# Hybrid block: gated linear attention, LRU, Strassen-type output projection

A Trainium2 kernel in Tile, and a series of changes to it. Each change is traced through the code, then its result is given.

The kernel runs GLA heads and LRU tiles over two halves of the prompt and spills their outputs to `mixd` in DRAM. Meanwhile `out_weights`, driven through the `pend` queue by `tick`, scales `w_out` by the gate and stores seven weight combinations per `f` in `wd`. The last phase multiplies in seven products per row pair: `seq` lists 16 pairs, 8 for each `f`, and operands and weights are split into a high and a low F32R part. Weights sit in slots `w0` to `w7`, operands in `a` slots handed out by `free`, raw combinations in `s` stages and results in `z` tiles. `work` lists what is traced after each product (g, k), and `in_order(True)` chains the instructions of each engine, SP included, in trace order.

## The inputs

The reference program's inputs, by name, type and shape:

~~~text
x_prompt: float32 [1, 2048, 1024]
x_sample: float32 [8, 1, 1024]
state_lru_h: float32 [1, 8, 1024]
state_lru_conv: float32 [1, 8, 3, 1024]
state_gla: float32 [1, 8, 4, 128, 256]
c_prompt: float32 [1, 1024]
c_sample: float32 [8, 1024]
g_norm: float32 [1, 1024]
w_ada: float32 [1, 1024, 3072]
b_ada: float32 [1, 3072]
w_in: float32 [1, 1024, 5136]
conv_w: float32 [1, 4, 1024]
conv_b: float32 [1, 1024]
w_gate_x: float32 [1, 8, 128, 128]
b_gate_x: float32 [1, 1024]
w_gate_a: float32 [1, 8, 128, 128]
b_gate_a: float32 [1, 1024]
lru_lambda: float32 [1, 1024]
w_gla_g2: float32 [1, 16, 512]
b_gla_g2: float32 [1, 512]
g_gla_norm: float32 [1, 4, 256]
w_out: float32 [1, 2048, 1024]
g_final: float32 [1024]
~~~

## The kernel

This version passes the check below. Parts that the changes do not touch are left out, as marked.

~~~python
import heapq
from contextlib import ExitStack, contextmanager
import concourse.bass as bass
import concourse.tile as tile
from concourse import mybir
from concourse._compat import with_exitstack
F32 = mybir.dt.float32
F32R = mybir.dt.float32r
I32 = mybir.dt.int32
AF = mybir.ActivationFunctionType
OP = mybir.AluOpType
P = 128
D = 1024
KT = D // P
T = 2048
TH = T // 2
NS = 8
H = 4
DK = 128
DV = 256
RANK = 16
EPS = 1e-6
# ... lines 23 to 25 left out
NROW = 46
KM = 16
PAD, PAD_XP = 16, 32
SEGS = (((0, 512), (512, 512)), ((0, 384), (384, 384), (768, 264)))
HEADS = (3, 0, 1, 2)
LRU_TILES = ((0,), (1, 2), (3, 4), (5, 6, 7))
CTS = (8, 0)
B11, T2, T1, B21, T3, B22, T4 = range(7)
A11, S2, S1, A12, S3, S4, A22 = range(7)
def dram(ap, off, pattern):
    return bass.AP(tensor=ap.tensor, offset=ap.offset + off, ap=pattern)
@with_exitstack
def hybrid_kernel(ctx, tc, i, o):
    nc = tc.nc
    V, S, G, PE, SP = nc.vector, nc.scalar, nc.gpsimd, nc.tensor, nc.sync
    const = ctx.enter_context(tc.tile_pool(name="const", bufs=1))
    dpool = ctx.enter_context(tc.tile_pool(name="dpool", bufs=1, space=bass.MemoryType.DRAM))
    psum = ctx.enter_context(tc.tile_pool(name="psum", bufs=1, space=bass.MemoryType.PSUM))
    def acc():
        return psum.tile([P, 512], F32, tag="acc", name="acc", bufs=4)
    def tps():
        return psum.tile([P, 512], F32, tag="tp", name="tp", bufs=2)
    mixd = dpool.tile([16, P, 16, P], F32, tag="mixd", name="mixd")
    gated = dpool.tile([P, 256], F32, tag="gated", name="gated")
    vsd = dpool.tile([H, NS, DV], F32, tag="vsd", name="vsd")
    wd = dpool.tile([2, 7, P, 4, 512], F32, tag="wd", name="wd")
    zd = dpool.tile([16, P, D], F32, tag="zd", name="zd")
    ident = const.tile([P, P], F32, name="ident")
    p1 = ExitStack()
    cp = p1.enter_context(tc.tile_pool(name="cp", bufs=1))
    hnp = p1.enter_context(tc.tile_pool(name="hnp", bufs=1))
    wp = p1.enter_context(tc.tile_pool(name="wp", bufs=2))
    xp = p1.enter_context(tc.tile_pool(name="xp", bufs=2))
    xp.tile([P, PAD_XP], F32, name="pad", bufs=1)
    jp = xp.tile([P, 512], I32, tag="f512", name="jp")[:, :P]
    G.iota(jp, pattern=[[1, P]], base=0, channel_multiplier=-1)
    V.tensor_scalar(ident, jp, 0.0, None, op0=OP.is_equal)
    stT = const.tile([P, KT, 20], F32, name="stT")
    mixs = const.tile([P, 16, NS], F32, name="mixs")
    sel4 = const.tile([P, NS], F32, name="sel4")
    sel2 = const.tile([P, 2, NS], F32, name="sel2")
# ... lines 67 to 69 left out
    mask = cp.tile([P, 1, P], F32, name="mask")
    V.tensor_scalar(mask[:, 0], jp, 0.0, None, op0=OP.is_ge)
    jc = cp.tile([P, 1], I32, name="jc")
    V.tensor_copy(jc, jp[:, 0:1])
    am = cp.tile([P, 4, P], F32, name="am")
    V.memset(am, 0.0)
    amh = cp.tile([P, 4, P], F32R, name="amh")
    aml = cp.tile([P, 4, P], F32R, name="aml")
    vecT = cp.tile([P, KT, NROW], F32, name="vecT")
    sc = cp.tile([P, KT, 32], F32, tag="sc", name="sc")
    V.memset(sc, 0.0)
    Gm = cp.tile([P, KT, 9], F32, name="Gm")
    Sh = cp.tile([P, KT, 9], F32, name="Sh")
    gsc = cp.tile([P, KT], F32, name="gsc")
    hbx = cp.tile([P, KT], F32, name="hbx")
    hba = cp.tile([P, KT], F32, name="hba")
    lc2 = cp.tile([P, KT], F32, name="lc2")
    lc4 = cp.tile([P, KT], F32, name="lc4")
    St = [cp.tile([P, DV], F32, name=f"S{h}") for h in range(H)]
    xac = cp.tile([P, KT, 3], F32, name="xac")
    hc = cp.tile([P, KT], F32, name="hc")
    g2s = cp.tile([P, H * DK], F32R, name="g2s")
# ... lines 92 to 94 left out
    def in_order(sp=False):
# ... lines 96 to 98 left out
        for x in list(traced):
            if id(x) in before or x.engine == SP.engine and not sp:
                continue
            if x.engine in last:
                tc.add_manual_dep(x, last[x.engine].name, mybir.DependencyInfo(
                    mybir.DependencyClass.NoSync, mybir.DependencyReason.DATA), reason="in_order")
            last[x.engine] = x
    def rsqrt(pool, out, ss, n, rows, scale):
        y = pool.tile([P, 16], F32, tag="rs_y", name="rs_y", bufs=1)[:rows, :n]
        t = pool.tile([P, 16], F32, tag="rs_t", name="rs_t", bufs=1)[:rows, :n]
        x = pool.tile([P, 16], F32, tag="rs_x", name="rs_x", bufs=1)[:rows, :n]
# ... lines 110 to 116 left out
    gls = hnp.tile([P, TH + NS], F32R, name="gls")
    for c in (0, 512, TH + NS - 512):
        S.copy(gls[:, c:c + 512], am)
    hnp.tile([P, PAD], F32, name="pad")
    hh = hnp.tile([P, KT, TH + 64], F32R, name="hh")
    hl = hnp.tile([P, KT, TH + 64], F32R, name="hl")
    def square_sum(pool, out, x, m, n, tag="f512"):
        junk = pool.tile([P, 1024], mybir.dt.bfloat16, tag=tag, name="junk", bufs=2)
        S.activation(junk[:m, :n], x, AF.Square, accum_out=out)
    def squares(pool, xt, m=P, tag="f512", ss=None, j0=0):
        if ss is None:
            ss = pool.tile([P, 4], F32, tag="ss", name="ss", bufs=2)
        for j, x in enumerate(xt, j0):
            square_sum(pool, ss[:m, j:j + 1], x[:m], m, D, tag)
        return ss
    def scales(pool, ss, n, m=P):
        rs = pool.tile([P, 4], F32, tag="rs", name="rs", bufs=2)
        rsqrt(pool, rs[:m, :n], ss[:m, :n], n, m, 1.0 / D)
        return rs
    def times(xt, rs, m=P, j0=0):
        for j, x in enumerate(xt, j0):
            V.tensor_scalar(x[:m], x[:m], rs[:m, j:j + 1], None, op0=OP.mult)
    def normalize(pool, xt, m=P, tag="f512"):
        times(xt, scales(pool, squares(pool, xt, m, tag), len(xt), m), m)
    def modulate(xt, g, kts):
        c = slice(g * 256, (g + 1) * 256)
        for k2 in range(kts[0], kts[1], 2):
            pt = tps().rearrange("p (k t) -> p k t", k=2)
            f = xp.tile([P, 2, 256], F32, tag="f512", name="hnf")
# ... lines 146 to 153 left out
    def turn(xt, k):
        pt = tps()
        for m, kt in enumerate(k):
            for j, x in enumerate(xt):
                PE.transpose(pt[:, (m * len(xt) + j) * P:(m * len(xt) + j + 1) * P], x[:, kt * P:(kt + 1) * P], ident)
        return pt
    def apply(pt, t0, k, m, low=True):
        c = slice(t0 * P, (t0 + m) * P)
        f = xp.tile([P, 512], F32, tag="f512", name="hnf")
# ... lines 163 to 169 left out
        def lower():
            V.tensor_tensor(l, f, h.bitcast(F32), op=OP.subtract)
# ... lines 172 to 174 left out
    def apply_first(pt, k, split):
        split(1)
        f = xp.tile([P, 512], F32, tag="f512", name="hnf").rearrange("p (k t) -> p k t", t=256)
# ... lines 178 to 184 left out
    def hn_load(g, now=True):
        xt = []
        for j in range(2):
            q = 2 * g + j
            if q in (0, 1, 7):
                x = xp.tile([P, TH + NS], F32, tag="xt", name="xt")[:, :D]
            elif q == 2:
                x = gp.tile([P, D], F32, tag="on", name="xo")
            else:
                x = gp.tile([P, D], F32, tag="vh" if q < 5 else "vl", name="xv", bufs=2)
# ... lines 195 to 200 left out
    fs = cp.tile([P, KT, NS], F32, name="fs")
    def modulate_samples(pool, xn):
        pt = tps()[:, :64].rearrange("p (k b) -> p k b", b=NS)
        for kt in range(KT):
            PE.transpose(pt[:, kt], xn[:NS, kt * P:(kt + 1) * P], ident[:NS, :NS])
        V.tensor_tensor(fs, pt, Gm[:, :, :NS], op=OP.mult)
        V.tensor_tensor(fs, fs, Sh[:, :, :NS], op=OP.add)
    def hn_sample():
        c = slice(TH, TH + NS)
        V.tensor_copy(hh[:, :, c], fs)
        V.tensor_tensor(hl[:, :, c], fs, hh[:, :, c].bitcast(F32), op=OP.subtract)
    parts = {}
    stores, splits, loads = [], [], []
    def weights(col, n, k0=0, nk=KT, samples=False, both=None, later=False, pieces=1):
        q = 48 if n == DV else 0
        c = slice(q, q + nk * n)
        if both is None:
            both = wp.tile([P, 2, 1088], F32R, tag="w", name="w", bufs=3)
# ... lines 219 to 221 left out
        if samples or not known:
            raw = wp.tile([P, 1088], F32, tag="wr", name="wr")[:, :nk * n].rearrange("p (k n) -> p k n", n=n)
# ... lines 224 to 235 left out
        else:
# ... lines 237 to 239 left out
            parts[col, k0] = dpool.tile([P, 2, nk * n], F32, tag=f"w{col}_{k0}", name="parts")
# ... lines 241 to 244 left out
    def split_parts(n=2):
        for _ in range(n):
            splits.pop(0)()
    def store_parts():
        while stores:
            SP.dma_start(*stores.pop(0))
    def value_weights(h, samples):
        n = DV + (RANK if h == HEADS[0] else 0)
        return [weights(V0 + h * DV, n, k0, 4, samples) for k0 in (0, 4)]
    drips = []
    def drip():
        if drips:
            drips.pop(0)()
# ... lines 258 to 265 left out
    def project_part(ps, w, kts):
        hi, lo, _ = w
        for kt in range(*kts):
            a, b = hh[:, kt, :512], hl[:, kt, :512]
            PE.matmul(ps, hi[:, kt], a, start=kt == 0, stop=False)
            PE.matmul(ps, hi[:, kt], b, start=False, stop=False)
            PE.matmul(ps, lo[:, kt], a, start=False, stop=kt == KT - 1)
# ... lines 273 to 287 left out
    st = stx.enter_context(tc.tile_pool(name="start", bufs=1))
    def x_pair(n):
        x = st.tile([P, 2, D], F32, tag=f"x{n}", name="x")
        return [x[:, 0], x[:, 1]]
    xt0 = x_pair(0) + x_pair(1)
    def load_x(t):
        SP.dma_start(xt0[t], i["x_prompt"][0, t * P:(t + 1) * P])
    crow = st.tile([P, D], F32, tag="crow", name="crow")[:9]
    rows = st.tile([NROW, D], F32, tag="rows", name="rows")
    g2r = st.tile([48, 512], F32, name="g2r")
    bsc = st.tile([P, KT], F32, name="bsc")
    def load_rows(q, rws):
        for r, n, w, src in rws:
            q.dma_start(rows[r:r + n, :w], src)
    def vectors(a, b, pv=None):
        pv = (tps() if pv is None else pv).rearrange("p (k r) -> p k r", r=64)
        for kt in range(KT):
            PE.transpose(pv[:, kt, :b], rows[:b, kt * P:(kt + 1) * P], ident[:b, :b])
        V.tensor_copy(vecT[:, :, a:b], pv[:, :, a:b])
    def constants():
# ... lines 308 to 310 left out
        la = st.tile([P, KT], F32, name="la")
        lb = st.tile([P, KT], F32, name="lb")
# ... lines 313 to 319 left out
    def rank_weights():
        g2h = st.tile([48, 512], F32R, name="g2h")
        ml = st.tile([P, 2], F32, name="ml")
# ... lines 323 to 330 left out
    with tc.tile_pool(name="ada", bufs=1, side="right") as ap:
        wa = []
        def load_ada(c, kts=(0, 4)):
            for kt in kts:
                for n in range(2):
                    w = ap.tile([P, 4, 256], F32, tag="wada", name="wada", bufs=8)
                    SP.dma_start(w, dram(i["w_ada"], kt * P * 3 * D + n * D + c * 256,
                                         [[3 * D, P], [P * 3 * D, 4], [1, 256]]))
                    wa.append(w)
# ... lines 340 to 358 left out
        xt45 = [xp.tile([P, TH + NS], F32, tag="xt", name="xt")[:, :D] for t in range(2)]
        for t in range(2):
            SP.dma_start(xt45[t], i["x_prompt"][0, (4 + t) * P:(5 + t) * P])
        wkq0.append(weights(Q0 + HEADS[0] * DK, DK, both=st.tile([P, 2, D], F32R, name="wq"), later=True))
# ... lines 363 to 372 left out
        pa = psum.tile([P, 4, P], F32, tag="kv", name="pa", bufs=1)
        pk0 = psum.tile([P, 512], F32, tag="o", name="pk0", bufs=1)
# ... lines 375 to 382 left out
        def ada_end(c, between=None):
            ar = st.tile([P, P], F32, tag="ar", name="ar", bufs=2)
# ... lines 385 to 433 left out
    xsr = st.tile([P, D], F32, tag="crow", name="xsr")
    SP.dma_start(xsr[:NS], i["x_sample"].rearrange("b s d -> (b s) d"))
    def first_head():
# ... lines 437 to 443 left out
            def lower():
                V.tensor_tensor(lo, ps[:, :DV], hi.bitcast(F32), op=OP.subtract)
# ... lines 446 to 450 left out
        def second(g, u, low=True):
            x = xt0[4 + 2 * g:6 + 2 * g]
            return apply(turn(x, (2 * u, 2 * u + 1)), 4 + 2 * g, (2 * u, 2 * u + 1), 2, low)
        def pair(a, kts):
            for kt in range(*kts):
                for tt in (a, a + 1):
                    if tt not in begun:
                        begun[tt] = acc()
                    value_mm(begun[tt][:, :n], slice(tt * P, (tt + 1) * P), wv0, n, (kt, kt + 1))
        with in_order():
# ... lines 461 to 476 left out
            vectors(4, NROW, psum.tile([P, 512], F32, tag="kv", name="pv", bufs=1))
# ... lines 478 to 481 left out
            def middle():
                second(0, 2)
                second(0, 3)
                d1.append(gla_decay(0, h, 0, True))
# ... lines 486 to 501 left out
        def rest():
            for f in ranks:
                f()
        return v, prep, rest
    gpx = ExitStack()
    gp = gpx.enter_context(tc.tile_pool(name="gp", bufs=1, side="right", reuse_waits="tile"))
    lp = hp = None
    hpx = ExitStack()
    def open_lp():
        nonlocal lp, hp
        stx.close()
        lp = p1.enter_context(tc.tile_pool(name="lp", bufs=1, reuse_waits="tile"))
        hp = hpx.enter_context(tc.tile_pool(name="hp", bufs=1, reuse_waits="tile"))
    def project(w, c0, n, mid=None):
        hi, lo, _ = w
        ps = acc()
        for kt in range(KT):
            a, b = hh[:, kt, c0:c0 + n], hl[:, kt, c0:c0 + n]
            PE.matmul(ps[:, :n], hi[:, kt], a, start=kt == 0, stop=False)
            PE.matmul(ps[:, :n], hi[:, kt], b, start=False, stop=False)
            PE.matmul(ps[:, :n], lo[:, kt], a, start=False, stop=kt == KT - 1)
            if mid and kt == 3:
                mid()
            if kt % 2:
                drip()
        return ps[:, :n]
    def spill(y, ct, half, c0, n):
        npr = min(n, TH - c0)
        t0 = (half * TH + c0) // P
        (G if half == 1 and ct in LRU_TILES[3][1:] else S).dma_start(
            mixd[t0:t0 + npr // P, :, ct].rearrange("t p c -> p t c"),
            y[:, :npr].rearrange("p (t c) -> p t c", c=P))
        if npr < n:
            V.tensor_copy(mixs[:, ct, :NS], y[:, npr:n])
    pend = []
    clock = [0, 0]
    glat = [0]
    def after(units, fn, gla=False):
        clock[1] += 1
        heapq.heappush(pend, (clock[0] + units, clock[1], fn, gla))
    def tick(units=1.0):
        clock[0] += units
        while pend and pend[0][0] <= clock[0]:
            e = heapq.heappop(pend)
            if e[3]:
                glat[0] = clock[0]
            e[2]()
    def flush():
        while pend:
            heapq.heappop(pend)[2]()
    def flush_gla():
        while any(e[3] for e in pend):
            e = min(e for e in pend if e[3])
            pend.remove(e)
            heapq.heapify(pend)
            e[2]()
    def ada_gate():
        pg = acc()
        def step(kt):
            ws = [xp.tile([P, TH + NS], F32, tag="xt", name="xt")[:, :D] for _ in range(2)]
            for n, w in enumerate(ws):
                SP.dma_start(w, i["w_ada"][0, (kt + n) * P:(kt + n + 1) * P, 2 * D:])
            def mm():
                for n in (1, 0):
                    for g in range(4):
                        PE.matmul(pg[32 * g:32 * g + 32, :256], sc[:, kt + n], ws[n][:, g * 256:(g + 1) * 256],
                                  start=kt == 0 and n == 1, stop=kt == KT - 2 and n == 0)
                if kt + 2 < KT:
                    step(kt + 2)
                else:
                    gr = xp.tile([P, 512], F32, tag="f512", name="gr")[:, :256]
                    S.copy(gr, pg[:, :256])
                    SP.dma_start(gated, gr)
                    after(4, out_weights)
            after(3, mm)
        step(0)
    halves = []
    def out_weights():
        def begin(q):
            g = hp.tile([P, 2, 256], F32, tag="g", name="g")
            bt = hp.tile([P, 2, 256], F32, tag="t", name="bt")
            SP.dma_start(g, dram(gated, (8 + 32 * q) * 256, [[0, P], [64 * 256, 2], [1, 256]]))
            SP.dma_start(bt, dram(i["b_ada"], 2 * D + q * 256, [[0, P], [512, 2], [1, 256]]))
            r = load(8 * q)
            def add():
                V.tensor_tensor(g, g, bt, op=OP.add)
                after(1, lambda: calm(lambda: step(8 * q, r, g)))
            after(4, add)
        def where(s):
            return s // 8, s // 4 % 2, s % 4
        def load(s):
            q, f, m = where(s)
            r = hp.tile([P, 2, 2, 256], F32, tag="r", name="r", bufs=2)
            for a in range(2):
                k = CTS[f] + 4 * a + m
                SP.dma_start(r[:, a], i["w_out"][0, k * P:(k + 1) * P].rearrange("p (b n) -> p b n", b=2)[:, :, q * 256:q * 256 + 256])
            return r
        def calm(f):
            if not halves and (any(e[3] for e in pend) or clock[0] < glat[0] + 1):
                after(0.5, lambda: calm(f))
            else:
                f()
        def step(s, r, g):
            for a in range(2):
                V.tensor_tensor(r[:, a], r[:, a], g, op=OP.mult)
            later = load(s + 1) if s % 8 < 7 else None
            after(1, lambda: calm(lambda: sums(s, r, g, later)))
        def sums(s, r, g, later):
            t = hp.tile([P, 3, 256], F32, tag="t", name="t")
            b11, b12, b21, b22 = r[:, 0, 0], r[:, 0, 1], r[:, 1, 0], r[:, 1, 1]
            V.tensor_tensor(t[:, 1], b22, b12, op=OP.subtract)
            V.tensor_tensor(b12, b12, b11, op=OP.subtract)
            V.tensor_tensor(t[:, 0], b22, b12, op=OP.subtract)
            V.tensor_tensor(t[:, 2], b21, t[:, 0], op=OP.subtract)
            def store():
                q, f, m = where(s)
                for x, ops in ((r[:, 0], (B11, T1)), (r[:, 1], (B21, B22)), (t, (T2, T3, T4))):
                    for n, k in enumerate(ops):
                        SP.dma_start(wd[f, k, :, m, q * 256:q * 256 + 256], x[:, n])
                if later is not None:
                    after(2.5, lambda: calm(lambda: step(s + 1, later, g)))
                elif q == 0:
                    after(1, lambda: begin(1))
            after(1, store)
        begin(0)
    def low_rank(src, r, t0, pool=None):
        m = r.stop - r.start
        g48 = (pool or gp).tile([P, 48], F32R, tag="g48", name="g48", bufs=4)
        V.tensor_copy(g48[r, :RANK], src)
        V.tensor_copy(g48[r, RANK:2 * RANK], src)
        V.tensor_tensor(g48[r, 2 * RANK:], src, g48[r, :RANK].bitcast(F32), op=OP.subtract)
        q = t0 // P % 4
        def turn48():
            if q == 0:
                pt48[0] = tps()
            PE.transpose(pt48[0][:48, q * P:q * P + m], g48[r].bitcast(F32), ident[r, r])
            if q == 3 or t0 == TH:
                V.tensor_copy(gls[:48, t0 - q * P:t0 + m], pt48[0][:48, :q * P + m])
        return turn48
    pt48 = [None]
    def sample_values(h, w, n):
        n4 = n // 4
        vs = gp.tile([P, DV], F32, tag="os", name="vs")
# ... lines 645 to 656 left out
        if n > DV:
            r = slice(96, 96 + NS)
            return low_rank(ps[r, DV - 3 * n4:n4], r, TH)
        return lambda: None
    def new_values():
        return [[gp.tile([P, 4, DV], F32R, tag=tag, name=tag, bufs=2) for _ in range(2)] for tag in ("vh", "vl")]
# ... lines 663 to 685 left out
    def decay(h, c0, n):
# ... lines 687 to 690 left out
        xb = gp.tile([P, 512], F32, tag="xb", name="xb", bufs=3)[:, :n]
        e = gp.tile([P, 512], F32, tag="e", name="e", bufs=2)[:, :n]
# ... lines 693 to 698 left out
    def gla_decay(half, h, s, begin=None, b=None):
# ... lines 700 to 707 left out
        if npr < n:
            smp = gp.tile([P, 3, NS], F32, tag="smp", name="smp")
# ... lines 710 to 713 left out
        f = gp.tile([P, 8], F32, tag="f", name="f", bufs=3)
# ... lines 715 to 718 left out
        mid = gp.tile([P, 4], F32, tag="mid", name="mid")
# ... lines 720 to 722 left out
        e2 = gp.tile([P, 512], F32, tag="e", name="e", bufs=2)
# ... lines 724 to 742 left out
    def gla_start(half, h, s, prep):
# ... lines 744 to 759 left out
        kT = [xp.tile([P, 512], F32R, tag="f512", name="kTh"), gp.tile([P, 512], F32R, tag="kTl", name="kTl")]
        S.copy(kT[0][:, :nch * P], pk[:, :nch * P])
        V.tensor_tensor(kT[1][:, :nch * P], pk[:, :nch * P], kT[0][:, :nch * P].bitcast(F32), op=OP.subtract)
        on = gp.tile([P, 4, DV], F32, tag="on", name="on")
        ss = gp.tile([P, 4], F32, tag="oss", name="oss")
# ... lines 765 to 767 left out
    def gla_chunk(half, h, s, c, prep, run, v):
# ... lines 769 to 772 left out
        pkv = psum.tile([P, 512], F32, tag="kv", name="pkv", bufs=1)[:, :DV]
# ... lines 774 to 778 left out
        po = psum.tile([P, 512], F32, tag="o", name="po", bufs=1)[:, :DV]
# ... lines 780 to 790 left out
    def gla_norm(nch, run):
        _, on, ss = run
        rs = gp.tile([P, 4], F32, tag="ors", name="ors")
        rsqrt(gp, rs[:, :nch], ss[:, :nch], nch, P, 1.0 / DV)
        for c in range(nch):
            V.tensor_scalar(on[:, c], on[:, c], rs[:, c:c + 1], None, op0=OP.mult)
    def sample_state(h, smp, b0, st, done):
        if b0 == 0:
            st[:] = [cp.tile([P, NS, 32], F32, tag="sc", name="qm"), gp.tile([P, DV], F32, tag="os", name="os")]
            V.memset(st[0], 0.0)
        qm = st[0]
        vb = xp.tile([P, 4, DV], F32, tag="xt", name="xt")
        SP.dma_start(vb, dram(vsd, (h * NS + b0) * DV, [[0, P], [DV, 4], [1, DV]]))
        s0 = xp.tile([P, 4, DV], F32, tag="xt", name="xt")
# ... lines 805 to 812 left out
    def sample_out(h, b0, st, s0, done):
        qm, os_ = st
        po = psum.tile([P, 512], F32, tag="o", name="po", bufs=1)[:, :DV]
# ... lines 816 to 822 left out
        ss = gp.tile([P, 4], F32, tag="oss2", name="oss2")
        rs = gp.tile([P, 4], F32, tag="ors2", name="ors2")
# ... lines 825 to 828 left out
    def silu2(w, c0, n):
        ps = project(w, c0, n)
        z = lp.tile([P, 512], F32, tag="zs", name="zs", bufs=4)[:, :n]
        S.activation(z, ps, AF.Tanh, scale=0.5)
        V.scalar_tensor_tensor(z, z, 1.0, ps, op0=OP.add, op1=OP.mult)
        return z
# ... lines 835 to 873 left out
        def finish(s):
            if (s, 1) not in zs or (s == 2 and os_[0] is None):
                after(1, lambda: finish(s), True)
                return
            gla_out(half, h, s, prep[s, "run"][1], os_[0] if s == 2 else None, [zs[s, 0], zs[s, 1]])
        def sample(smp, b0):
            sample_state(h, smp, b0, state, lambda: os_.__setitem__(0, state[1]))
# ... lines 881 to 912 left out
    def lru_units(half, last_a=None):
# ... lines 914 to 917 left out
        def t_(tag, dt=F32, extra=0):
            return lp.tile([P, TH + NS + extra], dt, tag=tag, name=tag)
# ... lines 920 to 976 left out
        def out(j, s, h, z):
            if not h:
                after(1, lambda: out(j, s, h, z))
                return
            c0, sn = SEGS[half][s]
            V.scalar_tensor_tensor(z, h[0][:, c0:c0 + sn], 0.5, z, op0=OP.mult, op1=OP.mult)
            spill(z, j, half, c0, sn)
        class Tile:
            pass
        def xa_load(j):
# ... lines 987 to 989 left out
            wg = lp.tile([P, 2, 2, P], F32R, tag="wg", name="wg", bufs=2)
# ... lines 991 to 994 left out
            raw = lp.tile([P, 2, P], F32, tag="wgr", name="wgr")
# ... lines 996 to 999 left out
            parts[j] = dpool.tile([P, 2, 2, P], F32, tag=f"wg{j}", name="parts")
# ... lines 1001 to 1019 left out
        def za_load(t):
            t.wz = weights(ZA + t.j * P, P)
        def za_unit(t, s):
            c0, sn = SEGS[half][s]
            z = silu2(t.wz, c0, sn)
            after(2, lambda: out(t.j, s, t.res, z))
            tick()
        return xa_load, xa_unit, za_load, za_unit
    def lru(half, js):
        xa_load, xa_unit, za_load, za_unit = lru_units(half)
        ss = range(len(SEGS[half]))
        for j in js:
            t = xa_load(j)
            for s in ss:
                xa_unit(t, s)
            za_load(t)
            for s in ss:
                za_unit(t, s)
    def lru_last_a(js):
        xa_load, xa_unit, za_load, za_unit = lru_units(0)
        xt = [hn_load(0)]
        lru(0, js[:-1])
        t = xa_load(js[-1])
        za_load(t)
        flush_gla()
        xt += [hn_load(1), hn_load(2)]
        for s in range(2):
            xa_unit(t, s)
            za_unit(t, s)
            for g in range(2 * s, 2 * s + 2):
                for k in range(0, KT, 2):
                    drips.append(lambda g=g, k=k: modulate(xt[g], g, (k, k + 2)))
                if g == 0:
                    drips.append(lambda: xt.append(hn_load(3, False)))
                if g == 1:
                    drips.append(lambda: normalize(xp, xt[3]))
        drips.append(hn_sample)
    for k, h in enumerate(HEADS):
        gla_head(0, h, wv0 if k == 0 else None)
        if k == 0:
# ... lines 1060 to 1064 left out
    halves.append(1)
    for k, h in enumerate(HEADS):
        gla_head(1, h)
        lru(1, LRU_TILES[k][:1] if k == 3 else LRU_TILES[k])
# ... lines 1069 to 1071 left out
    mp = ctx.enter_context(tc.tile_pool(name="mp", bufs=1, side="right", reuse_waits="tile"))
    def low(t):
        return t[:, 1].bitcast(F32)
    def hi_part(t, k=slice(0, 4), src=None):
        S.copy(t[:, 0, k], (low(t) if src is None else src)[:, k])
    def lo_part(t, k=slice(0, 4), src=None):
        V.tensor_tensor(t[:, 1, k], (low(t) if src is None else src)[:, k], t[:, 0, k].bitcast(F32), op=OP.subtract)
    wts = {}
    wplace = {}
    def load_w(f, q, place):
        pool = mp if place < 2 else wo
        w = wts[f, q] = pool.tile([P, 2, 4, 512], F32R, tag=f"w{place}", name="w")
        SP.dma_start(low(w), wd[f, q])
    def split_w(f, q, ks=range(4)):
        for k in ks:
            k = slice(k, k + 1)
            hi_part(wts[f, q], k)
            lo_part(wts[f, q], k)
    free = []
    def new_a():
        n = free.pop(0)
        return n, (mp if n < 4 else wo).tile([P, 2, 4, P], F32R, tag=f"a{n}", name="a")
    seq = [(0, p) for p in range(8)] + [(1, p) for p in (6, 7, 5, 4, 3, 2, 1, 0)]
    class Pair:
        def __init__(self, n):
            self.n = n
            self.f, self.p = seq[n]
            self.a = [None] * 7
            self.s = {}
        def rows(self, t, q):
            k = CTS[self.f] + 4 * q
            return mixd[2 * self.p + t, :, k:k + 4]
        def new(self, *ops):
            for q in ops:
                self.a[q] = new_a()
        def lo(self, q):
            return low(self.a[q][1])
        def hi(self, q):
            if q in self.s:
                self.new(q)
            hi_part(self.a[q][1], src=self.s.get(q))
        def lower(self, q):
            lo_part(self.a[q][1], src=self.s.get(q))
        def split(self, q):
            self.hi(q)
            self.lower(q)
        def stage(self, q, n):
            self.s[q] = wo.tile([P, 4, P], F32, tag=f"s{n}", name="s")
            return self.s[q]
        def load(self):
            self.a21 = wo.tile([P, 4, P], F32, tag="a21", name="a21")
            self.new(A22, A11, A12)
            SP.dma_start(self.a21, self.rows(1, 0))
            SP.dma_start(self.lo(A22), self.rows(1, 1))
            SP.dma_start(self.lo(A11), self.rows(0, 0))
            SP.dma_start(self.lo(A12), self.rows(0, 1))
        def combos(self, i):
            if i == 0:
                V.tensor_tensor(self.stage(S1, 0), self.a21, self.lo(A22), op=OP.add)
                self.hi(A11)
                V.tensor_tensor(self.stage(S2, 1), self.s[S1], self.lo(A11), op=OP.subtract)
            elif i == 1:
                V.tensor_tensor(self.stage(S3, 2), self.lo(A11), self.a21, op=OP.subtract)
            elif i == 2:
                V.tensor_tensor(self.stage(S4, 3), self.lo(A12), self.s[S2], op=OP.subtract)
                self.hi(S2)
                self.lower(A11)
            elif i == 3:
                self.lower(S2)
                self.hi(S1)
            elif i == 4:
                self.split(A12)
                self.hi(S3)
            elif i == 5:
                self.lower(S1)
                self.lower(S3)
                self.hi(S4)
            else:
                self.lower(S4)
                self.split(A22)
        def new_z(self):
            n = self.n
            if n == 2:
                self.z = [raw(0), raw(1)]
            else:
                z = wo.tile([P, 2, D], F32, tag=f"z{n if n < 2 else (n - 1) % 2}", name="z")
                self.z = [z[:, 0], z[:, 1]]
        def load_z(self, t):
            if self.f == 1 and self.p >= 6:
                self.z = pairs[self.p].z
                return
            if t == 0:
                self.new_z()
            self.load_x(self.z, (t,))
        def load_x(self, x, ts=(0, 1)):
            for t in ts:
                SP.dma_start(x[t], zd[2 * self.p + t] if self.f else i["x_prompt"][0, (2 * self.p + t) * P:(2 * self.p + t + 1) * P])
        def add_x(self):
            for t in range(2):
                V.tensor_tensor(self.z[t], self.z[t], self.x0[t], op=OP.add)
        def store_z(self):
            for t in range(2):
                SP.dma_start(zd[2 * self.p + t], self.z[t])
        def product(self, q, c=slice(0, 512), done=True):
            if q == 0:
                self.x, self.y, self.zz = acc(), tps(), acc()
            ps = (self.x, self.y, self.zz, self.x, self.y, self.zz, self.y)[q][:, c]
            t, w = self.a[q][1], wts[self.f, q]
            for k in range(4):
                for u, v in ((0, 0), (0, 1), (1, 0)):
                    PE.matmul(ps, t[:, u, k], w[:, v, k, c], start=q < 3 and (k, u, v) == (0, 0, 0),
                              stop=(k, u) == (3, 1), skip_group_check=True)
            if done:
                free.append(self.a[q][0])
        def sums(self, q, c=slice(0, 512)):
            t, n, ps = ((0, 1, None), (0, 1, self.y), (1, 1, self.zz), (0, 0, self.x),
                        (1, 1, self.y), (0, 1, self.zz), (1, 0, self.y))[q]
            z = self.z[t].rearrange("p (n c) -> p n c", n=2)
            if q == 0:
                self.p1 = wo.tile([P, 1, 512], F32, tag=f"p1{self.n % 2}", name="p1")
                S.copy(self.p1[:, 0], self.x)
                return
            if self.n < 2 and q == 3:
                S.copy(z[:, n], ps)
            else:
                first = self.n < 2 and q in (1, 2, 6)
                V.tensor_tensor(z[:, n, c], self.p1[:, 0] if first else z[:, n, c], ps[:, c], op=OP.add)
            if self.n < 2:
                return
            if q == 3:
                V.tensor_tensor(z[:, 1], z[:, 1], self.p1[:, 0], op=OP.add)
            if q == 5:
                z = self.z[1].rearrange("p (n c) -> p n c", n=2)
                V.tensor_tensor(z, z, self.p1.to_broadcast([P, 2, 512]), op=OP.add)
        def square(self, t, c=slice(0, D), n=None):
            if t == 0:
                self.sm = small()
            junk = wo.tile([P, D], mybir.dt.bfloat16, tag="junk", name="junk")
            n = t if n is None else n
            S.activation(junk[:, :c.stop - c.start], self.z[t][:, c], AF.Square, accum_out=self.sm[:, n:n + 1])
        def root(self):
            self.r = inverse_root(self.sm, self.sm[:, 0:2], P, 2)
        def end(self, t):
            V.scalar_tensor_tensor(self.z[t], self.z[t], self.r[:, t:t + 1], gfin, op0=OP.mult, op1=OP.mult)
        def store(self, t):
            SP.dma_start(o[0][0, (2 * self.p + t) * P:(2 * self.p + t + 1) * P], self.z[t])
    def small():
        return wo.tile([P, 16], F32, tag="sm", name="sm")
# ... lines 1220 to 1258 left out
    for q in range(2):
        mp.tile([P, 8192 // 2], F32R, tag=f"w{q}", name="place")
    for q in range(4):
        mp.tile([P, 1024], F32R, tag=f"a{q}", name="place")
    mp.tile([P, 8], F32, name="gap")
    load_w(0, 0, 0)
    for x in pairs[:2]:
        x.new(A11)
        r = wp.tile([P, 1088], F32, tag="wr", name="wr")[:, :D].rearrange("p (q k t) -> p q k t", q=2, k=4)
        SP.dma_start(r, mixd[2 * x.p + 1, :, CTS[0]:CTS[0] + 8].rearrange("p (q k) t -> p q k t", q=2))
        SP.dma_start(x.lo(A11), x.rows(0, 0))
        def first(x=x, r=r):
            V.tensor_tensor(r[:, 0], r[:, 0], r[:, 1], op=OP.add)
            V.tensor_tensor(r[:, 0], r[:, 0], x.lo(A11), op=OP.subtract)
            x.s[S2] = r[:, 0]
            x.split(A11)
# ... lines 1275 to 1280 left out
    xa_load, xa_unit, za_load, za_unit = lru_units(
        1, lambda: xp.tile([P, TH + NS], F32, tag="xt", name="xt"))
    ts = []
    for j in LRU_TILES[3][1:]:
        ts.append(xa_load(j))
        for q in range(3):
            xa_unit(ts[-1], q)
# ... lines 1288 to 1293 left out
    wo = ctx.enter_context(tc.tile_pool(name="wo", bufs=1, reuse_waits="tile"))
    def places(tag, n, bufs=1, dt=F32):
        for _ in range(bufs):
            wo.tile([P, n], dt, tag=tag, name="place", bufs=bufs)
    for q in range(2):
        places(f"raw{q}", D)
    gfin = wo.tile([P, D], F32, name="gfin")
    for q in range(2):
        places(f"p1{q}", 512)
    places("junk", D, 1, mybir.dt.bfloat16)
    places("a21", 512)
    places("sm", 16)
    wo.tile([P, 8], F32, name="gap")
# ... lines 1307 to 1318 left out
    def raw(n):
        return wo.tile([P, D], F32, tag=f"raw{n}", name="raw")
    pss = psum.tile([P, 512], F32, tag="o", name="pss", bufs=1)
    sraws = []
    def sample_rows(q):
        for n in range(2):
            sraws.append(raw(n))
            SP.dma_start(sraws[-1], i["w_out"][0, (2 * q + n) * P:(2 * q + n + 1) * P])
    def sample_mm(q):
        for g in (2, 3, 0, 1):
            k, n = 2 * q + g // 2, g % 2
            PE.matmul(pss[32 * g:32 * g + NS], mixs[:, k], sraws[k][:, n * 512:(n + 1) * 512],
                      start=q == 0, stop=q == KM // 2 - 1)
    smp = {}
    def sample_end(step):
        if step == 0:
            g, x = smp["g"], smp["x"] = raw(0), raw(1)
            SP.dma_start(g[:NS].rearrange("p (g n) -> p g n", g=4), dram(gated, 0, [[256, NS], [32 * 256, 4], [1, 256]]))
            SP.dma_start(x[:NS], dram(i["b_ada"], 2 * D, [[0, NS], [1, D]]))
        elif step == 1:
            V.tensor_tensor(smp["g"][:NS], smp["g"][:NS], smp["x"][:NS], op=OP.add)
            smp["ev"] = raw(1)[:, :512]
            G.memset(smp["ev"], 0.0)
        elif step == 2:
            for g in range(4):
                r = slice(32 * g, 32 * g + NS)
                S.copy(smp["ev"][r], pss[r])
        elif step < 5:
            n = step - 3
            c = slice(n * 512, (n + 1) * 512)
            pt = psum.tile([P, 512], F32, tag="kv", name="pt", bufs=1)
            PE.matmul(pt[:NS], sel2[:, n], smp["ev"], start=True, stop=True)
            V.tensor_tensor(smp["g"][:NS, c], pt[:NS], smp["g"][:NS, c], op=OP.mult)
        elif step == 5:
            smp["x"] = x = raw(1)
            SP.dma_start(x[:NS], i["x_sample"].rearrange("b s d -> (b s) d"))
        else:
# ... lines 1356 to 1358 left out
            junk = wo.tile([P, D], mybir.dt.bfloat16, tag="junk", name="junk")
# ... lines 1360 to 1363 left out
    def state_outputs(n):
        pt = psum.tile([P, 512], F32, tag="kv", name="pt", bufs=1)
# ... lines 1366 to 1378 left out
    def at(g, s, *fs):
        work.setdefault((g, s), []).extend(fs)
    x0, x1 = pairs[:2]
    def first_loads():
        load_w(0, T1, 2)
        for x in (x0, x1):
            x.a21 = (wo.tile([P, 4, P], F32, tag="a21", name="a21") if x is x0
                     else raw(0)[:, :512].rearrange("p (k t) -> p k t", k=4))
            x.new(A22, A12)
            SP.dma_start(x.a21, x.rows(1, 0))
            SP.dma_start(x.lo(A22), x.rows(1, 1))
        for x in (x0, x1):
            SP.dma_start(x.lo(A12), x.rows(0, 1))
        load_w(0, B21, 3)
        for x in (x0, x1):
            SP.dma_start(x.stage(S3, 2 + x.n), x.rows(0, 0))
        x0.new_z()
        x1.new_z()
    def first_x():
        x = wo.tile([P, 2, 2, D], F32, tag="w7", name="x")
        for n, y in enumerate((x0, x1)):
            y.x0 = [x[:, n, 0], x[:, n, 1]]
            y.load_x(y.x0)
    def first_s1(x):
        V.tensor_tensor(x.stage(S1, x.n), x.a21, x.lo(A22), op=OP.add)
    def first_a12(x):
        V.tensor_tensor(x.stage(S4, x.n), x.lo(A12), x.lo(A22), op=OP.subtract)
        x.split(A12)
    def first_s34(x):
        V.tensor_tensor(x.s[S3], x.s[S3], x.a21, op=OP.subtract)
        x.split(S3)
        V.tensor_tensor(x.s[S4], x.s[S4], x.s[S3], op=OP.add)
    def later(f, *a):
        return lambda: f(*a)
    at(0, 0, later(split_w, 0, T1), *[later(first_s1, x) for x in (x0, x1)],
       later(load_w, 0, T3, 4), *[later(x.split, S1) for x in (x0, x1)])
    at(0, 1, *[later(first_a12, x) for x in (x0, x1)], later(split_w, 0, B21), later(load_w, 0, B22, 5))
    at(0, 2, *[later(first_s34, x) for x in (x0, x1)], later(split_w, 0, T3), later(load_w, 0, T4, 6))
    at(0, 3, later(split_w, 0, B22), *[later(x.split, S4) for x in (x0, x1)], pairs[2].load)
    at(0, 4, later(split_w, 0, T4), later(x0.split, A22), later(pairs[2].combos, 0), later(x1.split, A22))
    at(0, 5, *[later(pairs[2].combos, k) for k in (1, 2, 3)], later(pairs[2].load_z, 0), later(pairs[2].load_z, 1), first_x)
    at(0, 6, *[later(pairs[2].combos, k) for k in (4, 5, 6)], pairs[3].load)
    at(1, 3, x0.add_x, x0.store_z)
    at(1, 5, x1.add_x)
    at(1, 6, x1.store_z)
    for n in range(2, 16):
        g = n - 1
        x, prev = pairs[n], pairs[n - 1]
        if prev.f:
# ... lines 1428 to 1431 left out
            at(g, 4, later(prev.store, 1))
        elif 2 < n < 8:
            at(g, 2, prev.store_z)
        if n + 1 < 16:
# ... lines 1436 to 1439 left out
        if n + 2 < 16:
            at(g, 3, pairs[n + 2].load)
    for q in range(8):
        g, k = 2 + q // 2, q % 2
        if q == 0:
            at(g, 3, later(sample_rows, 0))
        elif k:
            at(g, 6, later(sample_mm, q - 1), later(sample_rows, q))
        else:
            at(g, 3, later(sample_mm, q - 1), later(sample_rows, q))
    at(6, 3, later(sample_mm, 7), later(sample_end, 0))
    for k, (g, j) in enumerate(((8, 0), (8, 5), (9, 0), (9, 5), (9, 6), (10, 5))):
        at(g, j, later(sample_end, k + 1))
    at(11, 5, later(state_outputs, 0))
    at(12, 5, later(state_outputs, 1))
    at(6, 0, later(SP.dma_start, gfin, dram(i["g_final"], 0, [[0, P], [1, D]])))
    at(2, 5, later(load_w, 1, B11, 7))
    for k, q in enumerate((T2, T1, B21, T3, B22, T4)):
        at(6, k + 1, later(load_w, 1, q, k))
    for g, k, q, ks in ((3, 4, B11, (0, 1)), (3, 5, B11, (2, 3)), (6, 3, T2, (0, 1)), (6, 4, T2, (2, 3)),
                        (6, 5, T1, (0, 1)), (6, 6, T1, (2, 3)), (7, 0, B21, (0, 1)), (7, 1, B21, (2, 3)),
                        (7, 1, T3, (0,)), (7, 2, T3, (1, 2, 3)), (7, 3, B22, (0, 1, 2)), (7, 4, B22, (3,)),
                        (7, 4, T4, (0, 1)), (7, 5, T4, (2, 3))):
        at(g, k, later(split_w, 1, q, ks))
    before = None
    with in_order(True):
        first_loads()
        for g, group in enumerate([pairs[:2]] + [[x] for x in pairs[2:]]):
            for k in range(7):
                for x in group:
                    if x.n == 15 and k == 6:
                        break
                    x.product(k)
                    if before:
                        before()
                    before = later(x.sums, k)
                for f in work.get((g, k), ()):
                    f()
# ... lines 1478 to 1482 left out
_INS = ["x_prompt", "x_sample", "state_lru_h", "state_lru_conv", "state_gla", "c_prompt", "c_sample",
        "g_norm", "w_ada", "b_ada", "w_in", "conv_w", "conv_b", "w_gate_x", "b_gate_x", "w_gate_a",
        "b_gate_a", "lru_lambda", "w_gla_g2", "b_gla_g2", "g_gla_norm", "w_out", "g_final"]
_OUTS = [(1, 2048, 1024), (8, 1, 1024), (1, 1, 1024), (1, 1, 3, 1024), (1, 1, 4, 128, 256),
         (1, 8, 1024), (1, 8, 3, 1024), (1, 8, 4, 128, 256)]
def build(shapes):
    import concourse.bacc as bacc
    nc = bacc.Bacc("TRN2", target_bir_lowering=False, num_devices=1, dynamic_dma_scratch_size=2048)
    ins = {n: nc.dram_tensor(f"in_{n}_dram", shapes[n], F32, kind="ExternalInput").ap() for n in _INS}
    outs = [nc.dram_tensor(f"out_{k}_dram", s, F32, kind="ExternalOutput").ap() for k, s in enumerate(_OUTS)]
    with tile.TileContext(nc) as tc:
        hybrid_kernel(tc, ins, outs)
    return nc
def kernel(**inputs):
    import numpy as np
    from concourse.bass_utils import run_bass_kernel_spmd
    arrays = {f"in_{n}_dram": np.ascontiguousarray(inputs[n]) for n in _INS}
    nc = build({n: inputs[n].shape for n in _INS})
    r = run_bass_kernel_spmd(nc, [arrays], core_ids=[0])
    return tuple(r.results[0][f"out_{k}_dram"] for k in range(len(_OUTS)))
~~~

## The check

Each version is built for the chip and then run in the instruction-level simulator with its race detector on. The run must end, and the outputs must be finite and agree with the reference within bounds. A version can fail by a data race (a PSUM bank conflict among them), a semaphore race, a deadlock, NaN or inf, wrong values, a read of memory that it has not written, or a refusal by the build. The simulator fills memory that was never written with NaN and refuses most reads of bytes that still belong to an earlier tile. Tile gives a tile its slot at its first write; tiles of one tag take their slots in the order in which the code first writes them, while other ready work may be reordered; a deadlock over slots is found when the kernel is built.

## Change 1, to the kernel above

This one passes the check and is taken as given; some later changes start from it.

~~~diff
--- before.py
+++ after.py
@@ -535,17 +535,13 @@
             V.tensor_copy(mixs[:, ct, :NS], y[:, npr:n])
     pend = []
     clock = [0, 0]
-    glat = [0]
     def after(units, fn, gla=False):
         clock[1] += 1
         heapq.heappush(pend, (clock[0] + units, clock[1], fn, gla))
     def tick(units=1.0):
         clock[0] += units
         while pend and pend[0][0] <= clock[0]:
-            e = heapq.heappop(pend)
-            if e[3]:
-                glat[0] = clock[0]
-            e[2]()
+            heapq.heappop(pend)[2]()
     def flush():
         while pend:
             heapq.heappop(pend)[2]()
@@ -577,36 +573,28 @@
         step(0)
     halves = []
     def out_weights():
-        def begin(q):
-            g = hp.tile([P, 2, 256], F32, tag="g", name="g")
-            bt = hp.tile([P, 2, 256], F32, tag="t", name="bt")
-            SP.dma_start(g, dram(gated, (8 + 32 * q) * 256, [[0, P], [64 * 256, 2], [1, 256]]))
-            SP.dma_start(bt, dram(i["b_ada"], 2 * D + q * 256, [[0, P], [512, 2], [1, 256]]))
-            r = load(8 * q)
-            def add():
-                V.tensor_tensor(g, g, bt, op=OP.add)
-                after(1, lambda: calm(lambda: step(8 * q, r, g)))
-            after(4, add)
-        def where(s):
-            return s // 8, s // 4 % 2, s % 4
+        gb = hp.tile([P, D], F32, name="gb")
+        bt = hp.tile([P, D], F32, tag="r", name="bt")
+        SP.dma_start(gb.rearrange("p (g n) -> p g n", g=4), dram(gated, 8 * 256, [[0, P], [32 * 256, 4], [1, 256]]))
+        SP.dma_start(bt, dram(i["b_ada"], 2 * D, [[0, P], [1, D]]))
         def load(s):
-            q, f, m = where(s)
-            r = hp.tile([P, 2, 2, 256], F32, tag="r", name="r", bufs=2)
+            f, m, c = s // 8, s // 2 % 4, slice(s % 2 * 256, s % 2 * 256 + 256)
+            r = hp.tile([P, D], F32, tag="r", name="r").rearrange("p (a b n) -> p a b n", a=2, b=2)
             for a in range(2):
                 k = CTS[f] + 4 * a + m
-                SP.dma_start(r[:, a], i["w_out"][0, k * P:(k + 1) * P].rearrange("p (b n) -> p b n", b=2)[:, :, q * 256:q * 256 + 256])
-            return r
+                SP.dma_start(r[:, a], i["w_out"][0, k * P:(k + 1) * P].rearrange("p (b n) -> p b n", b=2)[:, :, c])
+            after(2, lambda: calm(lambda: sums(s, r, f, m, c)))
         def calm(f):
-            if not halves and (any(e[3] for e in pend) or clock[0] < glat[0] + 1):
+            if not halves and any(e[3] for e in pend):
                 after(0.5, lambda: calm(f))
             else:
                 f()
-        def step(s, r, g):
+        def sums(s, r, f, m, c):
+            g = gb.rearrange("p (b n) -> p b n", b=2)[:, :, c]
             for a in range(2):
                 V.tensor_tensor(r[:, a], r[:, a], g, op=OP.mult)
-            later = load(s + 1) if s % 8 < 7 else None
-            after(1, lambda: calm(lambda: sums(s, r, g, later)))
-        def sums(s, r, g, later):
+            after(1, lambda: calm(lambda: more(s, r, f, m, c)))
+        def more(s, r, f, m, c):
             t = hp.tile([P, 3, 256], F32, tag="t", name="t")
             b11, b12, b21, b22 = r[:, 0, 0], r[:, 0, 1], r[:, 1, 0], r[:, 1, 1]
             V.tensor_tensor(t[:, 1], b22, b12, op=OP.subtract)
@@ -614,16 +602,16 @@
             V.tensor_tensor(t[:, 0], b22, b12, op=OP.subtract)
             V.tensor_tensor(t[:, 2], b21, t[:, 0], op=OP.subtract)
             def store():
-                q, f, m = where(s)
                 for x, ops in ((r[:, 0], (B11, T1)), (r[:, 1], (B21, B22)), (t, (T2, T3, T4))):
-                    for n, k in enumerate(ops):
-                        SP.dma_start(wd[f, k, :, m, q * 256:q * 256 + 256], x[:, n])
-                if later is not None:
-                    after(2.5, lambda: calm(lambda: step(s + 1, later, g)))
-                elif q == 0:
-                    after(1, lambda: begin(1))
+                    for n, q in enumerate(ops):
+                        SP.dma_start(wd[f, q, :, m, c], x[:, n])
+                if s + 1 < 16:
+                    after(3, lambda: load(s + 1))
             after(1, store)
-        begin(0)
+        def begin():
+            V.tensor_tensor(gb, gb, bt, op=OP.add)
+            load(0)
+        after(3, begin)
     def low_rank(src, r, t0, pool=None):
         m = r.stop - r.start
         g48 = (pool or gp).tile([P, 48], F32R, tag="g48", name="g48", bufs=4)
@@ -1401,19 +1389,18 @@
             y.load_x(y.x0)
     def first_s1(x):
         V.tensor_tensor(x.stage(S1, x.n), x.a21, x.lo(A22), op=OP.add)
-    def first_a12(x):
-        V.tensor_tensor(x.stage(S4, x.n), x.lo(A12), x.lo(A22), op=OP.subtract)
-        x.split(A12)
     def first_s34(x):
-        V.tensor_tensor(x.s[S3], x.s[S3], x.a21, op=OP.subtract)
-        x.split(S3)
-        V.tensor_tensor(x.s[S4], x.s[S4], x.s[S3], op=OP.add)
+        s3, s4 = x.s[S3], x.stage(S4, x.n)
+        V.tensor_tensor(s3, s3, x.a21, op=OP.subtract)
+        V.tensor_tensor(s4, x.lo(A12), x.lo(A22), op=OP.subtract)
+        V.tensor_tensor(s4, s4, s3, op=OP.add)
     def later(f, *a):
         return lambda: f(*a)
     at(0, 0, later(split_w, 0, T1), *[later(first_s1, x) for x in (x0, x1)],
        later(load_w, 0, T3, 4), *[later(x.split, S1) for x in (x0, x1)])
-    at(0, 1, *[later(first_a12, x) for x in (x0, x1)], later(split_w, 0, B21), later(load_w, 0, B22, 5))
-    at(0, 2, *[later(first_s34, x) for x in (x0, x1)], later(split_w, 0, T3), later(load_w, 0, T4, 6))
+    at(0, 1, later(split_w, 0, B21), *[later(first_s34, x) for x in (x0, x1)], later(load_w, 0, B22, 5))
+    at(0, 2, *[later(x.split, A12) for x in (x0, x1)], later(split_w, 0, T3), *[later(x.split, S3) for x in (x0, x1)],
+       later(load_w, 0, T4, 6))
     at(0, 3, later(split_w, 0, B22), *[later(x.split, S4) for x in (x0, x1)], pairs[2].load)
     at(0, 4, later(split_w, 0, T4), later(x0.split, A22), later(pairs[2].combos, 0), later(x1.split, A22))
     at(0, 5, *[later(pairs[2].combos, k) for k in (1, 2, 3)], later(pairs[2].load_z, 0), later(pairs[2].load_z, 1), first_x)
~~~

## Change 2, on top of change 1

~~~diff
--- before.py
+++ after.py
@@ -1141,8 +1141,10 @@
             n = self.n
             if n == 2:
                 self.z = [raw(0), raw(1)]
+            elif n == 5:
+                self.z = spare()
             else:
-                z = wo.tile([P, 2, D], F32, tag=f"z{n if n < 2 else (n - 1) % 2}", name="z")
+                z = wo.tile([P, 2, D], F32, tag=f"z{(n - 1) % 2 if 2 < n < 5 else n % 2}", name="z")
                 self.z = [z[:, 0], z[:, 1]]
         def load_z(self, t):
             if self.f == 1 and self.p >= 6:
@@ -1306,6 +1308,9 @@
     free[:] = range(4, 12)
     def raw(n):
         return wo.tile([P, D], F32, tag=f"raw{n}", name="raw")
+    def spare():
+        x = wo.tile([P, 2, 4, 512], F32R, tag="w7", name="x").bitcast(F32)
+        return [x[:, n].rearrange("p a b -> p (a b)")[:, :D] for n in range(2)]
     pss = psum.tile([P, 512], F32, tag="o", name="pss", bufs=1)
     sraws = []
     def sample_rows(q):
@@ -1375,10 +1380,9 @@
             x.new(A22, A12)
             SP.dma_start(x.a21, x.rows(1, 0))
             SP.dma_start(x.lo(A22), x.rows(1, 1))
+        load_w(0, B21, 3)
         for x in (x0, x1):
             SP.dma_start(x.lo(A12), x.rows(0, 1))
-        load_w(0, B21, 3)
-        for x in (x0, x1):
             SP.dma_start(x.stage(S3, 2 + x.n), x.rows(0, 0))
         x0.new_z()
         x1.new_z()
@@ -1440,10 +1444,10 @@
     at(11, 5, later(state_outputs, 0))
     at(12, 5, later(state_outputs, 1))
     at(6, 0, later(SP.dma_start, gfin, dram(i["g_final"], 0, [[0, P], [1, D]])))
-    at(2, 5, later(load_w, 1, B11, 7))
+    at(4, 5, later(load_w, 1, B11, 7))
     for k, q in enumerate((T2, T1, B21, T3, B22, T4)):
         at(6, k + 1, later(load_w, 1, q, k))
-    for g, k, q, ks in ((3, 4, B11, (0, 1)), (3, 5, B11, (2, 3)), (6, 3, T2, (0, 1)), (6, 4, T2, (2, 3)),
+    for g, k, q, ks in ((5, 4, B11, (0, 1)), (5, 5, B11, (2, 3)), (6, 3, T2, (0, 1)), (6, 4, T2, (2, 3)),
                         (6, 5, T1, (0, 1)), (6, 6, T1, (2, 3)), (7, 0, B21, (0, 1)), (7, 1, B21, (2, 3)),
                         (7, 1, T3, (0,)), (7, 2, T3, (1, 2, 3)), (7, 3, B22, (0, 1, 2)), (7, 4, B22, (3,)),
                         (7, 4, T4, (0, 1)), (7, 5, T4, (2, 3))):
~~~

The change puts pair 5's `z` in a `w7` tile from `spare()`, renumbers later `z` tags, loads `B11` into `w7` at (4, 5), and moves the `B21` load earlier. Two things are to be checked: whether pair 5's last use of its `w7` tile can complete before the `B11` load must issue, and whether each renumbered `z` tag is free when its next pair loads.

Tag `w7` has one slot. `first_x` fills it at (0, 5) and `add_x` last reads it at (1, 5). Pair 5 is group 4, and its `sums(0)`, traced after `product(1)` at (4, 1), already indexes `self.z`, so its `spare()` tile is loaded before that. The last readers of that tile are the two DMAs of `store_z`, which `at(g, 2, prev.store_z)` lists for n = 6 at (5, 2). The `B11` load stands at (4, 5), between the two.

`in_order(True)` chains SP in trace order. The `B11` DMA waits for `w7`; the slot is released by the stores at (5, 2); those stores are chained behind the `B11` DMA. One slot, two tiles and one queue close the circle, so the build cannot place the load.

The renumbered tags are free: pair 6 takes `z0` after pair 3's store at (3, 2), and pair 7 takes `z1` after pair 4's at (4, 2). The kernel deadlocks on `w7` alone.

Verdict: it deadlocks.

Result: the version deadlocked.

~~~text
DeadlockException: Deadlock detected!
Tile w_12836 (needed by I-12837, InstDMACopy from kernel.py::1072) is waiting for a slot of tag 'w7' of pool 'wo' (bufs=1); all of that tag's slots are held by x_12682.
If the tiles on a line above must be live at the same time, raise bufs= for their tag or give some of them another tag.
  line 1491, in kernel: nc = build({n: inputs[n].shape for n in _INS})
  line 1484, in build: with tile.TileContext(nc) as tc:
~~~

## Change 3, on top of change 1

~~~diff
--- before.py
+++ after.py
@@ -1306,6 +1306,9 @@
     free[:] = range(4, 12)
     def raw(n):
         return wo.tile([P, D], F32, tag=f"raw{n}", name="raw")
+    def spare():
+        x = wo.tile([P, 2, 4, 512], F32R, tag="w7", name="x").bitcast(F32)
+        return [x[:, n].rearrange("p a b -> p (a b)")[:, :D] for n in range(2)]
     pss = psum.tile([P, 512], F32, tag="o", name="pss", bufs=1)
     sraws = []
     def sample_rows(q):
@@ -1375,10 +1378,9 @@
             x.new(A22, A12)
             SP.dma_start(x.a21, x.rows(1, 0))
             SP.dma_start(x.lo(A22), x.rows(1, 1))
+        load_w(0, B21, 3)
         for x in (x0, x1):
             SP.dma_start(x.lo(A12), x.rows(0, 1))
-        load_w(0, B21, 3)
-        for x in (x0, x1):
             SP.dma_start(x.stage(S3, 2 + x.n), x.rows(0, 0))
         x0.new_z()
         x1.new_z()
@@ -1440,10 +1442,10 @@
     at(11, 5, later(state_outputs, 0))
     at(12, 5, later(state_outputs, 1))
     at(6, 0, later(SP.dma_start, gfin, dram(i["g_final"], 0, [[0, P], [1, D]])))
-    at(2, 5, later(load_w, 1, B11, 7))
+    at(4, 5, later(load_w, 1, B11, 7))
     for k, q in enumerate((T2, T1, B21, T3, B22, T4)):
         at(6, k + 1, later(load_w, 1, q, k))
-    for g, k, q, ks in ((3, 4, B11, (0, 1)), (3, 5, B11, (2, 3)), (6, 3, T2, (0, 1)), (6, 4, T2, (2, 3)),
+    for g, k, q, ks in ((5, 4, B11, (0, 1)), (5, 5, B11, (2, 3)), (6, 3, T2, (0, 1)), (6, 4, T2, (2, 3)),
                         (6, 5, T1, (0, 1)), (6, 6, T1, (2, 3)), (7, 0, B21, (0, 1)), (7, 1, B21, (2, 3)),
                         (7, 1, T3, (0,)), (7, 2, T3, (1, 2, 3)), (7, 3, B22, (0, 1, 2)), (7, 4, B22, (3,)),
                         (7, 4, T4, (0, 1)), (7, 5, T4, (2, 3))):
~~~

The change defines `spare()` without a call, moves the `B11` load and splits for the second `f` two groups later, and issues the `B21` load before the `A12` and `S3` loads. Two things are to be checked: whether `B11` is loaded and split in `w7` before its first `product`, and whether the reordered SP loads all get their slots without waiting on later work.

Nothing calls `spare()`, so the printed lines write two tiles in `w7`: the `x` of `first_x`, written at (0, 5), and `B11` for `f` = 1. The readers of `x` are the `add_x` calls at (1, 3) and (1, 5). The load at (4, 5) follows both, so its slot wait points back. The splits at (5, 4) and (5, 5) cover `ks` 0 to 3. `seq` gives `f` = 1 from pair 8, which is group 7, so the first `product` that reads `B11` is at (7, 0), after load and splits in trace order, and Tile adds the data waits.

`in_order(True)` chains SP, so a load must not need a slot that a later DMA frees. `w3` is first written here and next at (6, 4). The `A12` tiles come from `x.new(A22, A12)` in the first loop, with numbers popped from `free`, hence held by no operand. `S3` uses `s2` and `s3`, next asked for by `combos` at (0, 5). None of these slots has a holder whose readers stand behind the loads, so the order is feasible.

Verdict: it passes the check.

Result: the version passed the check.

## Change 4, on top of change 1

~~~diff
--- before.py
+++ after.py
@@ -1375,10 +1375,9 @@
             x.new(A22, A12)
             SP.dma_start(x.a21, x.rows(1, 0))
             SP.dma_start(x.lo(A22), x.rows(1, 1))
+        load_w(0, B21, 3)
         for x in (x0, x1):
             SP.dma_start(x.lo(A12), x.rows(0, 1))
-        load_w(0, B21, 3)
-        for x in (x0, x1):
             SP.dma_start(x.stage(S3, 2 + x.n), x.rows(0, 0))
         x0.new_z()
         x1.new_z()
~~~

The change issues `load_w(0, B21, 3)` before the `A12` loads and merges the `A12` and `S3` loads of the first two pairs into one loop. Two things are to be checked: whether the slots of `w3`, `A12` and `S3` become free without work queued behind these loads, and whether `first_s34` reads `A12` and `S3` only after their own loads have landed.

`load_w(0, B21, 3)` writes tag `w3` of `wo`; the only other printed writer of that tag is the `T3` load at (6, 4). The `A12` tiles are created by `x.new(A22, A12)` in the first loop, and `new_a` pops numbers from `free`, where `product` puts an operand's number once its matmuls are traced, so no operand holds them. `x.stage(S3, 2 + x.n)` gives tags `s2` and `s3`, first written by these DMAs and asked for again by `pairs[2].combos` at (0, 5). With SP chained by `in_order(True)`, no load here waits for a tile whose readers stand behind it.

`first_s34` is listed at (0, 1), after all of `first_loads` in trace order. It reads `x.s[S3]` and `x.lo(A12)`, the very tiles the DMAs write, so Tile records a read-after-write on each. The Trainium skill's page "DMA: Bandwidth & Descriptors" says only the full semaphore count means the data has landed, and V waits on that count, not on queue position. The order of the five DMAs therefore changes no value.

Verdict: it passes the check.

Result: the version passed the check.

## Change 5, on top of change 4

~~~diff
--- before.py
+++ after.py
@@ -1141,8 +1141,10 @@
             n = self.n
             if n == 2:
                 self.z = [raw(0), raw(1)]
+            elif n == 5:
+                self.z = spare()
             else:
-                z = wo.tile([P, 2, D], F32, tag=f"z{n if n < 2 else (n - 1) % 2}", name="z")
+                z = wo.tile([P, 2, D], F32, tag=f"z{(n - 1) % 2 if 2 < n < 5 else n % 2}", name="z")
                 self.z = [z[:, 0], z[:, 1]]
         def load_z(self, t):
             if self.f == 1 and self.p >= 6:
@@ -1306,6 +1308,9 @@
     free[:] = range(4, 12)
     def raw(n):
         return wo.tile([P, D], F32, tag=f"raw{n}", name="raw")
+    def spare():
+        x = wo.tile([P, 2, 4, 512], F32R, tag="w7", name="x").bitcast(F32)
+        return [x[:, n].rearrange("p a b -> p (a b)")[:, :D] for n in range(2)]
     pss = psum.tile([P, 512], F32, tag="o", name="pss", bufs=1)
     sraws = []
     def sample_rows(q):
~~~

The change gives pair 5 a `z` made by `spare()` from a `w7` tile and renumbers the `z` tags of later pairs, leaving the `B11` load into `w7` at (2, 5). Two things are to be checked: whether pair 5's `z` and `B11` hold the `w7` slot at disjoint times in issue order, and whether each renumbered `z` tag's earlier user is finished when it is reloaded.

`w7` has one slot. `load_w(1, B11, 7)` takes it at (2, 5), after the `add_x` readers of `first_x`, which end at (1, 5). `B11` is read by `product(0)` of every `f` = 1 pair, groups 7 to 14, so pair 15 at (14, 0) is its last reader. In the version it starts from, pair 5 shares `z0` with pair 3, whose `store_z` is at (3, 2), so pair 5's `load_z` stands behind that store. No `at` line moves, hence pair 5's DMA in `load_x` asks for `w7` after `B11` has it.

That DMA waits for `w7`. The slot needs pair 15's `product(0)`. That product needs pair 15's `A11`, which `pairs[n + 2].load` puts on SP at (12, 3). `in_order(True)` chains SP, so this load is behind pair 5's waiting DMA. The circle is closed, with one slot for two tiles whose lifetimes overlap.

The `z` tags hold: pair 6 follows pair 3 on `z0`, stored at (3, 2), and pair 7 follows pair 4 on `z1`, stored at (4, 2).

Verdict: it deadlocks.

Result: the version deadlocked.

~~~text
DeadlockException: Deadlock detected!
Tile x_12688 (needed by I-12689, InstDMACopy from kernel.py::1158) is waiting for a slot of tag 'w7' of pool 'wo' (bufs=1); all of that tag's slots are held by w_12532.
If the tiles on a line above must be live at the same time, raise bufs= for their tag or give some of them another tag.
  line 1491, in kernel: nc = build({n: inputs[n].shape for n in _INS})
  line 1484, in build: with tile.TileContext(nc) as tc:
~~~

## Change 6, to the kernel above

~~~diff
--- before.py
+++ after.py
@@ -542,10 +542,7 @@
     def tick(units=1.0):
         clock[0] += units
         while pend and pend[0][0] <= clock[0]:
-            e = heapq.heappop(pend)
-            if e[3]:
-                glat[0] = clock[0]
-            e[2]()
+            heapq.heappop(pend)[2]()
     def flush():
         while pend:
             heapq.heappop(pend)[2]()
~~~

The change makes `tick` run popped entries without recording the clock in `glat`, so `glat[0]` stays 0 in the test inside `calm`. Two things are to be checked: whether the `hp` tiles `g`, `t` and `r` can still be released in issue order when `calm` lets steps run sooner, and whether every slice of `wd` is stored before `load_w` reads it.

Each link of `out_weights` queues the next: `add` queues `step`, `step` queues `sums`, `sums` queues `store`, `store` queues the next `step` or `begin(1)`. `r` has two slots. `step` for s loads s + 1, and s + 2 is loaded in the next `step`, which only the `store` of s queues, after its four DMAs out of `r`. `t` is rewritten only after `store` has traced its three DMAs, and the second `g` only after the eighth `step` has used the first. An earlier clock cannot reorder links that call one another, so every slot wait points backward.

With `glat[0]` at 0, `clock[0] < glat[0] + 1` is false once the clock reaches 1, and the chain starts later than that. `calm` now delays only for `any(e[3] for e in pend)`, one of the two conditions it had, and no GLA entry depends on this chain. Each of the 16 stores, seven slices each, 112 in all, is traced no later than in the kernel above, while the `load_w` calls keep their places.

Verdict: it passes the check.

Result: the version passed the check.

## Change 7, to the kernel above

~~~diff
--- before.py
+++ after.py
@@ -1387,10 +1387,9 @@
             x.new(A22, A12)
             SP.dma_start(x.a21, x.rows(1, 0))
             SP.dma_start(x.lo(A22), x.rows(1, 1))
+        load_w(0, B21, 3)
         for x in (x0, x1):
             SP.dma_start(x.lo(A12), x.rows(0, 1))
-        load_w(0, B21, 3)
-        for x in (x0, x1):
             SP.dma_start(x.stage(S3, 2 + x.n), x.rows(0, 0))
         x0.new_z()
         x1.new_z()
~~~

The change issues `load_w(0, B21, 3)` ahead of the `A12` loads and puts the `A12` and `S3` loads of the first two pairs in one loop. Two things are to be checked: whether `first_a12` and `first_s34` read `A12` and `S3` only after those loads land, and whether each moved load's slot can be freed without work behind it on the SP queue.

`first_loads` is traced whole before any `work` entry. `first_a12`, at (0, 1), reads `x.lo(A12)`, and `first_s34`, at (0, 2), reads `x.s[S3]`; these are the same tiles the DMAs fill. Tile turns each read into a wait on the DMA's completion, and the Trainium skill's page "DMA: Bandwidth & Descriptors" makes the full count the sign that the data has landed. `first_a12` also subtracts before its own `x.split(A12)`, so the rows are raw when read. Neither reader relies on where its DMA stands on the queue.

`in_order(True)` chains SP. The moved weight load writes `w3`, whose next tile is `T3` at (6, 4). The `A12` tiles were taken by `x.new(A22, A12)` in the first loop with numbers `free` gave out, so no operand holds them. `S3` writes `s2` for `x0` and `s3` for `x1`, tags that `combos` asks for next at (0, 5). No slot has an earlier holder whose readers stand behind these DMAs, so nothing on SP waits for its own successor.

Verdict: it passes the check.

Result: the version passed the check.

## Change 8, to the kernel above

~~~diff
--- before.py
+++ after.py
@@ -1133,11 +1133,12 @@
             elif i == 1:
                 V.tensor_tensor(self.stage(S3, 2), self.lo(A11), self.a21, op=OP.subtract)
             elif i == 2:
-                V.tensor_tensor(self.stage(S4, 3), self.lo(A12), self.s[S2], op=OP.subtract)
                 self.hi(S2)
                 self.lower(A11)
             elif i == 3:
                 self.lower(S2)
+                s = self.s[S4] = self.s[S2]
+                V.tensor_tensor(s, self.lo(A12), s, op=OP.subtract)
                 self.hi(S1)
             elif i == 4:
                 self.split(A12)
~~~

The change computes `S4` in place over the `S2` stage tile, one `combos` step later, instead of in its own `s3` stage. Two things are to be checked: whether `hi(S2)` and `lower(S2)` have both read the stage tile before the subtract overwrites it, and whether `self.lo(A12)` still holds the unsplit rows when the subtract reads it.

`hi(S2)` in step 2 is an `S.copy` from `self.s[S2]`; `lower(S2)`, first in step 3, is a V subtraction reading the same stage. The new line follows both in the trace. `lower(S2)` is on V ahead of it, and Tile records the write-after-read against both it and the `S.copy`, so both have finished reading before V overwrites. The operation is elementwise with output and second input at the same addresses, so each element is read before its own place is written. `self.s[S4]` names the result, and `hi(S4)` and `lower(S4)` read it in steps 5 and 6.

`self.lo(A12)` is filled by the DMA in `load`. The only printed line in `combos` that overwrites it is `self.split(A12)` in step 4, behind the subtraction in step 3, so the rows are raw and `S4` is still A12 - S2. The tile in tag `s1` now lives until step 6; for pair 2 that is at (0, 6), ahead of `pairs[3].load`, which pair 3's steps need.

Verdict: it passes the check.

Result: the version passed the check.
